# A change to a kernel

A Trainium2 kernel in Tile. Each change is traced through the code before it is run; then its result is given, and at the end why.

## The inputs

From the reference program:

~~~python
D_MODEL = 1024
BATCH = 1
SEQ = 2048
DEPTH = 2
N_A_LAYERS = DEPTH // 2
N_B_LAYERS = DEPTH - N_A_LAYERS
CHUNK = 128
A_EXPAND = 2
A_WIDTH = A_EXPAND * D_MODEL
A_GROUPS = 16
A_GROUP_DIM = A_WIDTH // A_GROUPS
HEAD_DIM = 64
N_Q_HEADS = D_MODEL // HEAD_DIM
N_KV_HEADS = max(1, N_Q_HEADS // 8)
Q_PER_KV = N_Q_HEADS // N_KV_HEADS
B_WIDTH = N_Q_HEADS * HEAD_DIM
KV_WIDTH = N_KV_HEADS * HEAD_DIM
WINDOW = 128
ROPE_THETA = 10000.0
EPS = 1e-5
kernel_name = "yoco_gmlp_swa_sink_hybrid"
_drawn_inputs = setup_inputs
def setup_inputs(seed: int = 0) -> dict:
    key = jax.random.key(seed)
    ks = jax.random.split(key, 20)
    f32 = jnp.float32
    nrm = lambda k, shp, sc: jax.random.normal(k, shp, f32) * sc
    return {
        "x": nrm(ks[0], (BATCH, SEQ, D_MODEL), 1.0),
        "a_norm_g": 1.0 + nrm(ks[1], (N_A_LAYERS, D_MODEL), 0.02),
        "a_w_in": nrm(ks[2], (N_A_LAYERS, D_MODEL, 3 * A_WIDTH), D_MODEL ** -0.5),
        "a_ln_g": 1.0 + nrm(ks[3], (N_A_LAYERS, A_WIDTH), 0.02),
        "a_ln_b": nrm(ks[4], (N_A_LAYERS, A_WIDTH), 0.02),
        "a_ws": nrm(ks[5], (N_A_LAYERS, A_GROUPS, CHUNK, CHUNK), 0.5 * CHUNK ** -0.5),
        "a_bs": 1.0 + nrm(ks[6], (N_A_LAYERS, A_GROUPS, CHUNK), 0.02),
        "a_w_out": nrm(ks[7], (N_A_LAYERS, A_WIDTH, D_MODEL), 0.5 * A_WIDTH ** -0.5),
        "kv_norm_g": 1.0 + nrm(ks[8], (D_MODEL,), 0.02),
        "w_kv": nrm(ks[9], (D_MODEL, 2 * KV_WIDTH), D_MODEL ** -0.5),
        "b_kv": nrm(ks[10], (2 * KV_WIDTH,), 0.02),
        "b_norm_g": 1.0 + nrm(ks[11], (N_B_LAYERS, D_MODEL), 0.02),
        "b_w_in": nrm(ks[12], (N_B_LAYERS, D_MODEL, 2 * B_WIDTH), D_MODEL ** -0.5),
        "b_bq": nrm(ks[13], (N_B_LAYERS, B_WIDTH), 0.02),
        "b_sinks": nrm(ks[14], (N_B_LAYERS, N_Q_HEADS), 1.0),
        "b_w_out": nrm(ks[15], (N_B_LAYERS, B_WIDTH, D_MODEL), B_WIDTH ** -0.5),
        "final_norm_g": 1.0 + nrm(ks[16], (D_MODEL,), 0.02),
    }
def setup_inputs(seed=0):
    import zlib
    import numpy as np
    out = dict(_drawn_inputs(seed))
    spreads = {}
    factors = {'a_norm_g': 5.861,
     'a_ln_g': 8.0,
     'a_ln_b': 8.0,
     'a_bs': 8.0,
     'kv_norm_g': 8.0,
     'b_kv': 4.956,
     'b_norm_g': 8.0,
     'b_bq': 8.0,
     'b_sinks': 64.0,
     'final_norm_g': 8.179}
    for name, (base, spread) in spreads.items():
        noise = np.random.default_rng([zlib.crc32(name.encode()), seed]).standard_normal(out[name].shape)
        drawn = base * np.exp(spread * noise) if base else spread * noise
        out[name] = __import__('jax').numpy.asarray(drawn.astype(out[name].dtype))
    for name, factor in factors.items():
        out[name] = (out[name] * factor).astype(out[name].dtype)
    return out
~~~

## The kernel

This version passes the check below. Lines that stand in the diff are not repeated here, as marked.

~~~python
# ... lines 1 to 3 stand in the diff
import concourse.bass as bass
import concourse.tile as tile
from concourse import mybir
from concourse._compat import with_exitstack
from concourse.masks import make_identity
F32 = mybir.dt.float32
F32R = mybir.dt.float32r
AF = mybir.ActivationFunctionType
ALU = mybir.AluOpType
P = 128
S = 2048
D = 1024
KD = D // P
TB = 512
NB = S // TB
TT = TB // P
AW = 2048
NJ = AW // P
NQ = 4
HD = 64
RING = 6
EPS = 1e-5
SC = HD ** -0.5
NEG = -3.0e38
# ... lines 28 to 33 stand in the diff
    nc = tc.nc
    V, A, G, PE = nc.vector, nc.scalar, nc.gpsimd, nc.tensor
# ... lines 36 to 42 stand in the diff
    hD = [[dram.tile([P, TB], F32, name=f"h{b}_{k}", tag=f"h{b}_{k}") for k in range(KD)] for b in range(NB)]
    rD = [dram.tile([P, TB], F32, name=f"r{b}", tag=f"r{b}") for b in range(NB)]
    wkvD = [dram.tile([P, 1024], F32, name=f"wkv{i}", tag=f"wkv{i}") for i in range(2)]
    wqgD = [dram.tile([P, 1024], F32, name=f"wqg{i}", tag=f"wqg{i}") for i in range(16)]
    def slot(dt=F32):
        return gen.tile([P, TB], dt, name="s", tag="s")
    def bank():
        return psum.tile([P, 512], F32, name="ps", tag="ps")
    ident = glob.tile([P, P], F32, name="ident")
    make_identity(nc, ident)
    ident_r = glob.tile([P, P], F32R, name="ident_r")
# ... lines 54 to 60 stand in the diff
    g_sb = glob.tile([P, 4, KD], F32, name="g_sb")
    nc.sync.dma_start(g_sb, gains)
    a_g, kv_g, b_g, f_g = (g_sb[:, i, :] for i in range(4))
    def split(hi, lo, src, lo_eng=None):
        A.copy(hi, src)
        (lo_eng or V).tensor_tensor(lo, src, hi.bitcast(F32), ALU.subtract)
    def mm3(ps, ah, al, bh, bl, first, last):
# ... lines 68 to 80 stand in the diff
    def fetch():
        if pos[0] >= len(order):
            return
        raw = wpool.tile([P, 1024], F32, name="w_raw", bufs=W_RAW_BUFS)
        nc.sync.dma_start(raw, order[pos[0]])
        wh = wpool.tile([P, 1024], F32R, name="w_hi")
        wl = wpool.tile([P, 1024], F32R, name="w_lo")
        split(wh, wl, raw)
        pos[0] += 1
        ready.append((wh, wl))
    def weights():
        while len(ready) < LOOKAHEAD:
            if pos[0] >= len(order):
                break
            fetch()
        return ready.popleft()
    def sumsq_step(acc, src):
        sq = slot()
        A.activation(sq, src, AF.Square)
        if acc is None:
# ... lines 101 to 122 stand in the diff
        ws_sb = ac.tile([P, NJ, P], F32, name="ws_sb")
        nc.sync.dma_start(ws_sb, wsT)
        G.affine_select(out=ws_sb, in_=ws_sb, pattern=[[0, NJ], [1, P]], base=0, channel_multiplier=-1,
                        compare_op=ALU.is_ge, fill=0.0)
        lngb_sb = ac.tile([P, 2, NJ], F32, name="lngb_sb")
        nc.sync.dma_start(lngb_sb, lngb)
        ln_g, ln_b = lngb_sb[:, 0, :], lngb_sb[:, 1, :]
        cb = ac.tile([P, NJ, P], F32, name="cb")
        nc.sync.dma_start(cb.rearrange("p j t -> p (j t)"), bs.partition_broadcast(P))
        def load_x(b):
            xr, acc = [], None
            for k in range(KD):
                t = slot()
                nc.sync.dma_start(t, xT[b, k])
# ... lines 137 to 144 stand in the diff
                h = xpool.tile([P, TB], F32R, name="x_hi")
                l = xpool.tile([P, TB], F32R, name="x_lo")
                split(h, l, xr[k])
                xh.append(h)
                xl.append(l)
            return xh, xl
        def make_cb():
            for q in range(4):
                ps = bank()
                PE.matmul(ps, ones, ws_sb[:, 4 * q:4 * q + 4, :], start=True, stop=True)
                for i in range(4):
                    j = 4 * q + i
                    V.scalar_tensor_tensor(cb[:, j, :], ps[:, i * P:(i + 1) * P], ln_b[:, j:j + 1], cb[:, j, :],
                                           ALU.mult, ALU.add)
        pre_jobs = [(wkv[i], wkvD[i], kv_g[:, 4 * i:4 * i + 4], 4) for i in range(2)]
        pre_jobs += [(wqg[i], wqgD[i], b_g[:, 4 * (i % 2):4 * (i % 2) + 4], 4) for i in range(8)]
        pre_jobs += [(wqg[i], wqgD[i], b_g, 8) for i in range(8, 16)]
        def prescale():
            if not pre_jobs:
                return
            src, dst, g, nk = pre_jobs.pop(0)
            w = pre.tile([P, 1024], F32, name="pw")
            nc.sync.dma_start(w, src)
            w3 = w.rearrange("p (k n) -> p k n", k=nk)
            G.tensor_tensor(w3, w3, g[:, :, None].broadcast_to([P, nk, 1024 // nk]), ALU.mult)
            nc.sync.dma_start(dst, w)
        def vphase(xh, xl):
            vt = [[None] * 4 for _ in range(TT)]
            st = [sm.tile([P, 4, 6], F32, name="bst", bufs=8) for _ in range(TT)]
            for cbk in range(4):
                pss = [bank() for _ in range(TT)]
                for u in range(4):
                    wh, wl = weights()
                    wh = wh.rearrange("p (k n) -> p k n", k=2)
                    wl = wl.rearrange("p (k n) -> p k n", k=2)
                    for t in range(TT):
                        for k2 in range(2):
# ... lines 182 to 187 stand in the diff
                    V.bn_stats(st[t][:, cbk, :], v)
                    vt[t][cbk] = v
            for t in range(TT):
                mv = sm.tile([P, 2], F32, name="mv")
                V.bn_aggr(mv, st[t])
                ve = sm.tile([P, 1], F32, name="ve")
                V.tensor_scalar(ve, mv[:, 1:2], EPS, None, ALU.add)
                rs = sm.tile([P, 1], F32, name="rs")
                G.tensor_tensor(rs, ve, neghalf, ALU.pow)
# ... lines 197 to 209 stand in the diff
            psm = bank()
            for t in range(TT):
                PE.matmul(psm[:, t * P:(t + 1) * P], vt[t][j // 4][:, (j % 4) * P:(j % 4 + 1) * P], ws_sb[:, j, :],
                          start=True, stop=True)
            sv = slot()
            V.scalar_tensor_tensor(sv.rearrange("p (c t) -> p c t", c=TT), psm.rearrange("p (c t) -> p c t", c=TT),
                                   ln_g[:, j:j + 1], cb[:, j, None, :].broadcast_to([P, TT, P]), ALU.mult, ALU.add)
            V.tensor_tensor(sv, psu, sv, ALU.mult)
            G.tensor_tensor(sv, sv, sg, ALU.mult)
            h, l = slot(F32R), slot(F32R)
            split(h, l, sv)
            yh.append(h)
            yl.append(l)
        def outproj_a(b, yh, yl):
            acc = None
# ... lines 225 to 266 stand in the diff
    nc.sync.dma_start(bq_sb, bq.partition_broadcast(P))
    bkv_sb = bc.tile([P, 256], F32, name="bkv_sb")
    nc.sync.dma_start(bkv_sb, bkv.partition_broadcast(P))
    sink_sb = bc.tile([P, 16], F32, name="sink_sb")
    nc.sync.dma_start(sink_sb, sinks.partition_broadcast(P))
    kst = bc.tile([P, 2, 2, RING, P], F32R, name="kst")
# ... lines 273 to 297 stand in the diff
        n = nt * nh * HD
        a, bb = slot()[:, :n], slot()[:, :n]
        av, bv = (z.rearrange("p (t h d) -> p t h d", t=nt, h=nh) for z in (a, bb))
        G.tensor_tensor(av, src, cs, ALU.mult)
        V.tensor_tensor(bv, src, sn, ALU.mult)
        a2, b2 = (z.rearrange("p (n f d) -> p n f d", f=2, d=32) for z in (a, bb))
        V.tensor_tensor(a2[:, :, 0, :], a2[:, :, 0, :], b2[:, :, 1, :], ALU.subtract)
        V.tensor_tensor(a2[:, :, 1, :], a2[:, :, 1, :], b2[:, :, 0, :], ALU.add)
        return a
    def natural(ps, t2, t, w2, hh, hl):
        for k in range(KD):
            wh, wl = w2[k // 4]
# ... lines 310 to 344 stand in the diff
        qs = slot()
        V.tensor_tensor(qs.rearrange("p (t n) -> p t n", t=2), ps.rearrange("p (t n) -> p t n", t=2),
# ... lines 347 to 369 stand in the diff
        if c == 0:
            band, m0, halves = slice(0, RING, RING - 1), 2, (cur, prv)
        elif cur == 0:
            band, m0, halves = slice(0, RING, RING - 1), 0, (cur, prv)
        else:
            band, m0, halves = slice(prv, cur + 1), 1, (prv, cur)
        kv = q // 2
        mask = msk[:, m0:m0 + 2, :].rearrange("p a k -> p (a k)")
        mx = sm.tile([P, 4], F32, name="mx")
        den = sm.tile([P, 4], F32, name="den")
        sp = []
        for hp in range(2):
            ps = bank()
            s = slot()
# ... lines 384 to 390 stand in the diff
                h = 2 * hp + h2
                V.tensor_tensor_reduce(s[:, h2 * 256:(h2 + 1) * 256], ps[:, h2 * 256:(h2 + 1) * 256], mask, scale=1.0,
                                       scalar=NEG, op0=ALU.add, op1=ALU.max, accum_out=mx[:, h:h + 1])
            sp.append(s)
        sk = sink_sb[:, 4 * q:4 * q + 4]
        m = sm.tile([P, 4], F32, name="m")
        V.scalar_tensor_tensor(m, mx, SC, sk, ALU.mult, ALU.max)
        nm = sm.tile([P, 4], F32, name="nm")
        V.tensor_scalar(nm, m, -1.0, None, ALU.mult)
        es = sm.tile([P, 4], F32, name="es")
        V.tensor_tensor(es, sk, m, ALU.subtract)
        A.activation(es, es, AF.Exp)
        for h in range(4):
            sh = sp[h // 2][:, (h % 2) * 256:(h % 2 + 1) * 256]
            A.activation(sh, sh, AF.Exp, bias=nm[:, h:h + 1], scale=SC, accum_out=den[:, h:h + 1])
        V.tensor_tensor(den, den, es, ALU.add)
        rd = sm.tile([P, 4], F32, name="rd")
        V.reciprocal(rd, den)
        for h in range(4):
# ... lines 410 to 428 stand in the diff
            for ck in range(2):
                w = vst[:, halves[ck], kv, par:par + 2, :].rearrange("p r d -> p (r d)")
                for x in pT[ck]:
# ... lines 432 to 506 stand in the diff
    x = f("x")[0]
    w_in, w_out = f("a_w_in")[0], f("a_w_out")[0]
    bw_in, bw_out = f("b_w_in")[0], f("b_w_out")[0]
    w_kv = f("w_kv")
    a = {}
    a["xT"] = c(x.reshape(NB, TB, KD, P).transpose(0, 2, 3, 1))
    a["wv"] = c(w_in[:, AW:2 * AW].reshape(4, 2, P, 4, 512).transpose(3, 0, 2, 1, 4)).reshape(16, P, 1024)
    ug = np.stack([w_in[:, :AW], w_in[:, 2 * AW:]])
    a["wug"] = c(ug.reshape(2, KD, P, NJ, P).transpose(3, 0, 2, 1, 4)).reshape(32, P, 1024)
    a["wao"] = c(w_out.reshape(2, 8, P, KD, P).transpose(3, 0, 2, 1, 4)).reshape(16, P, 1024)
    a["wkv"] = c(w_kv.reshape(2, 4, P, 256).transpose(0, 2, 1, 3)).reshape(2, P, 1024)
# ... lines 518 to 524 stand in the diff
    a["gains"] = c(gains.reshape(4, KD, P).transpose(2, 0, 1))
    a["lngb"] = c(np.stack([f("a_ln_g")[0], f("a_ln_b")[0]]).reshape(2, NJ, P).transpose(2, 0, 1))
    a["bq"] = c(f("b_bq")[0])
    a["bkv"] = c(f("b_kv"))
    a["sinks"] = c(f("b_sinks")[0])
    inv = np.power(np.float32(10000.0), -np.arange(0, HD, 2, dtype=np.float32) / np.float32(HD)).astype(np.float32)
    ang = np.arange(S, dtype=np.float32)[:, None] * inv[None, :]
    cs = np.stack([np.cos(ang), np.sin(ang)], axis=1).astype(np.float32)
    cs = np.concatenate([cs, cs], axis=-1)
    a["rot"] = c(cs.reshape(NB, TT, P, 2, HD).transpose(0, 2, 3, 1, 4))
    qi, kj = np.arange(P)[:, None], np.arange(P)[None, :]
    neg = np.float32(NEG)
    mc = np.where(kj <= qi, np.float32(0), neg)
    mp = np.where(kj > qi, np.float32(0), neg)
    a["masks"] = c(np.stack([mc, mp, mc, np.full((P, P), neg)], axis=1).astype(np.float32))
    return a
_INS = ["xT", "wv", "wug", "wao", "wkv", "wqg", "wbo", "wsT", "bs", "gains", "lngb", "bq", "bkv", "sinks",
        "rot", "masks"]
def build(arrays):
    import concourse.bacc as _bacc
    nc = _bacc.Bacc("TRN2", target_bir_lowering=False, num_devices=1)
    args = [nc.dram_tensor(f"in_{n}", arrays[n].shape, F32, kind="ExternalInput").ap() for n in _INS]
    args.append(nc.dram_tensor("out_T", (D, S), F32, kind="ExternalOutput").ap())
    with tile.TileContext(nc) as tc:
        trunk(tc, *args)
    return nc
def kernel(**inputs):
    from concourse.bass_utils import run_bass_kernel_spmd as _run
    arrays = _layout(inputs)
    nc = build(arrays)
    r = _run(nc, [{f"in_{n}": arrays[n] for n in _INS}], core_ids=[0])
    return np.ascontiguousarray(r.results[0]["out_T"].T).reshape(1, S, D)
~~~

## The check

Each version is built for the chip and then run in the instruction-level simulator with its race detector on. The run must end, and the outputs must be finite and agree with the reference within bounds. A version can fail by a data race, a semaphore race, a deadlock, NaN or inf, wrong values, a read of memory that it has not written, or a refusal by the build. The simulator fills memory that was never written with NaN and refuses most reads of bytes that still belong to an earlier tile. Tile gives a tile its slot at its first write; tiles of one tag take their slots in the order in which the code first writes them, while other ready work may be reordered; a deadlock over slots is found when the kernel is built. The race detector takes semaphore waits and drains, with what follows from them, as order. Queue order serves between TensorE's matmuls and transposes, except in the row-tile case below; on another engine it does not order a compute instruction's write after an earlier compute instruction's read, whatever the distance. It also counts as data races, when nothing orders them, two engines on one PSUM bank and 32-partition quadrant, reads included; two matmuls from different row tiles of one tiling mode into one bank and quadrant; and two Pool instructions in which different Q7 cores both read or both write the same 16 partitions, the cores being counted from each operand's start partition. A wait on an engine's compute instruction covers its earlier compute instructions. Most reads of SBUF or PSUM bytes last written under another tensor's name are refused, padding included.

## Change 1, to the kernel above

~~~diff
--- before.py
+++ after.py
@@ -1,3 +1,4 @@
+import heapq
 from collections import deque
 from contextlib import ExitStack
 import numpy as np
@@ -28,6 +29,15 @@
 W_RAW_BUFS = 3
 W_BUFS = 4
 LOOKAHEAD = 3
+GEN_BUFS = 40
+PIECES = "k00 k01 q00 q01 g00 q10 q11 g01 q20 q21 g10 q30 q31 g11 g20 g21 g30 g31".split()
+ATT0 = 10
+ATT_STEP = 1.7
+S_T = 3
+T_PV = 2
+K_T = 3
+Q_T = 3
+HN0 = 37
 @with_exitstack
 def trunk(ctx: ExitStack, tc: tile.TileContext, xT, wv, wug, wao, wkv, wqg, wbo, wsT, bs, gains, lngb,
           bq, bkv, sinks, rot, masks, out):
@@ -36,7 +46,7 @@
     glob = ctx.enter_context(tc.tile_pool(name="glob", bufs=1))
     wpool = ctx.enter_context(tc.tile_pool(name="wpool", bufs=W_BUFS))
     xpool = ctx.enter_context(tc.tile_pool(name="xpool", bufs=8))
-    gen = ctx.enter_context(tc.tile_pool(name="gen", bufs=43))
+    gen = ctx.enter_context(tc.tile_pool(name="gen", bufs=GEN_BUFS))
     sm = ctx.enter_context(tc.tile_pool(name="sm", bufs=6))
     psum = ctx.enter_context(tc.tile_pool(name="psum", bufs=8, space=bass.MemoryType.PSUM))
     dram = ctx.enter_context(tc.tile_pool(name="dram", bufs=1, space=bass.MemoryType.DRAM))
@@ -54,7 +64,7 @@
     V.tensor_copy(ident_r, ident)
     ones = glob.tile([P, P], F32, name="ones")
     V.memset(ones, 1.0)
-    inv_d = glob.tile([P, 1], F32, name="inv_d")
+    inv_d = glob.tile([P, P], F32, name="inv_d")
     V.memset(inv_d, 1.0 / D)
     neghalf = glob.tile([P, 1], F32, name="neghalf")
     V.memset(neghalf, -0.5)
@@ -68,13 +78,30 @@
         PE.matmul(ps, ah, bh, start=first, stop=False)
         PE.matmul(ps, ah, bl, start=False, stop=False)
         PE.matmul(ps, al, bh, start=False, stop=last)
+    now = [0]
+    events = []
+    def at(when, fn):
+        heapq.heappush(events, (when, len(seq), fn))
+        seq.append(0)
+    seq = []
+    def after(n, fn):
+        at(now[0] + n, fn)
+    def half():
+        now[0] += 1
+        while events and events[0][0] <= now[0]:
+            heapq.heappop(events)[2]()
     order = []
     for b in range(NB):
         order += [wv[i] for i in range(16)] + [wug[i] for i in range(32)] + [wao[i] for i in range(16)]
     for b in range(NB):
-        order += [wkvD[0], wkvD[1]]
-        for q in range(NQ):
-            order += [wqgD[2 * q], wqgD[2 * q + 1], wqgD[8 + 2 * q], wqgD[9 + 2 * q]]
+        for p in PIECES:
+            kind, i, j = p[0], int(p[1]), int(p[2])
+            if kind == "k" and j == 0:
+                order += wkvD
+            elif kind == "q" and j == 0:
+                order += wqgD[2 * i:2 * i + 2]
+            elif kind == "g":
+                order.append(wqgD[8 + 2 * i + j])
         order += [wbo[i] for i in range(8)]
     ready = deque()
     pos = [0]
@@ -101,22 +128,53 @@
             return sq
         G.tensor_tensor(acc, acc, sq, ALU.add)
         return acc
-    def rnorm(acc):
+    def rnorm(acc, done, wait=2):
+        def first():
+            ps = bank()
+            PE.matmul(ps, inv_d, acc, start=True, stop=True)
+            dg = slot()
+            d3 = dg.rearrange("p (c t) -> p c t", c=TT)
+            idb = ident[:, None, :].broadcast_to([P, TT, P])
+            V.tensor_tensor(d3, ps.rearrange("p (c t) -> p c t", c=TT), idb, ALU.mult)
+            m4 = sm.tile([P, TT], F32, name="m4")
+            V.tensor_reduce(m4, d3, mybir.AxisListType.X, ALU.add)
+            V.tensor_scalar(m4, m4, EPS, None, ALU.add)
+            r4 = sm.tile([P, TT], F32, name="r4")
+            G.tensor_tensor(r4, m4, neghalf.broadcast_to([P, TT]), ALU.pow)
+            V.tensor_tensor(d3, idb, r4[:, :, None].broadcast_to([P, TT, P]), ALU.mult)
+            def second():
+                ps2 = bank()
+                PE.matmul(ps2, ones, dg, start=True, stop=True)
+                r = slot()
+                A.copy(r, ps2)
+                done(r)
+            after(wait, second) if wait else second()
+        after(wait, first) if wait else first()
+    def proj(xh, xl):
+        wh, wl = weights()
         ps = bank()
-        for c in range(TT):
-            PE.matmul(ps[:, c:c + 1], acc[:, c * P:(c + 1) * P], inv_d, start=True, stop=True)
-        m4 = sm.tile([P, TT], F32, name="m4")
-        V.tensor_scalar(m4, ps[:, 0:TT], EPS, None, ALU.add)
-        r4 = sm.tile([P, TT], F32, name="r4")
-        G.tensor_tensor(r4, m4, neghalf.broadcast_to([P, TT]), ALU.pow)
-        dg = slot()
-        V.tensor_tensor(dg.rearrange("p (c t) -> p c t", c=TT), ident[:, None, :].broadcast_to([P, TT, P]),
-                        r4[:, :, None].broadcast_to([P, TT, P]), ALU.mult)
-        ps2 = bank()
-        PE.matmul(ps2, ones, dg, start=True, stop=True)
-        r = slot()
-        A.copy(r, ps2)
-        return r
+        for k in range(KD):
+            ks = slice(k * P, (k + 1) * P)
+            mm3(ps, wh[:, ks], wl[:, ks], xh[k], xl[k], k == 0, k == KD - 1)
+            if k % 4 == 3:
+                half()
+        return ps
+    def hn_steps(b, hh, hl):
+        box = []
+        def step(k):
+            if not box:
+                r = slot()
+                nc.sync.dma_start(r, rD[b])
+                box.append(r)
+            raw = slot()
+            nc.sync.dma_start(raw, hD[b][k])
+            G.tensor_tensor(raw, raw, box[0], ALU.mult)
+            h = xpool.tile([P, TB], F32R, name="x_hi")
+            l = xpool.tile([P, TB], F32R, name="x_lo")
+            split(h, l, raw)
+            hh.append(h)
+            hl.append(l)
+        return [lambda k=k: step(k) for k in range(KD)]
     with ExitStack() as actx:
         ac = actx.enter_context(tc.tile_pool(name="ac", bufs=1))
         pre = actx.enter_context(tc.tile_pool(name="pre", bufs=2))
@@ -137,8 +195,7 @@
                 xr.append(t)
                 acc = sumsq_step(acc, t)
             return xr, acc
-        def make_xn(xr, acc):
-            r = rnorm(acc)
+        def make_xn(xr, r):
             xh, xl = [], []
             for k in range(KD):
                 V.scalar_tensor_tensor(xr[k], xr[k], a_g[:, k:k + 1], r, ALU.mult, ALU.mult)
@@ -182,6 +239,8 @@
                             k = 2 * u + k2
                             ts = slice(t * P, (t + 1) * P)
                             mm3(pss[t], xh[k][:, ts], xl[k][:, ts], wh[:, k2, :], wl[:, k2, :], k == 0, k == KD - 1)
+                        if t % 2:
+                            half()
                 for t in range(TT):
                     v = slot()
                     A.copy(v, pss[t])
@@ -197,13 +256,6 @@
                 for cbk in range(4):
                     V.tensor_scalar(vt[t][cbk], vt[t][cbk], mv[:, 0:1], rs, ALU.subtract, ALU.mult)
             return vt
-        def proj(xh, xl):
-            wh, wl = weights()
-            ps = bank()
-            for k in range(KD):
-                ks = slice(k * P, (k + 1) * P)
-                mm3(ps, wh[:, ks], wl[:, ks], xh[k], xl[k], k == 0, k == KD - 1)
-            return ps
         def gate(j, vt, psu, psg, yh, yl):
             sg = slot()
             A.activation(sg, psg, AF.Silu)
@@ -225,42 +277,52 @@
             for n in range(KD):
                 xr = slot()
                 nc.sync.dma_start(xr, xT[b, n])
-                w2 = [weights(), weights()]
                 ps = bank()
                 for c in range(NJ):
-                    wh, wl = w2[c // 8]
+                    if c % 8 == 0:
+                        wh, wl = weights()
                     cs = slice((c % 8) * P, (c % 8 + 1) * P)
                     mm3(ps, wh[:, cs], wl[:, cs], yh[c], yl[c], c == 0, c == NJ - 1)
+                    if c % 4 == 3:
+                        half()
                 V.tensor_tensor(xr, ps, xr, ALU.add)
                 nc.sync.dma_start(hD[b][n], xr)
                 acc = sumsq_step(acc, xr)
-            r = rnorm(acc)
-            nc.sync.dma_start(rD[b], r)
+            rnorm(acc, lambda r: nc.sync.dma_start(rD[b], r), 3)
         xr, acc = load_x(0)
-        make_cb()
-        xh, xl = make_xn(xr, acc)
+        got = []
+        rnorm(acc, got.append, 0)
+        xh, xl = make_xn(xr, got.pop())
+        after(8, make_cb)
         for b in range(NB):
             vt = vphase(xh, xl)
             yh, yl = [], []
             pend = None
             for j in range(NJ):
                 psu = proj(xh, xl)
-                psg = proj(xh, xl)
                 if pend:
                     gate(*pend)
+                psg = proj(xh, xl)
                 pend = (j, vt, psu, psg, yh, yl)
                 if j % 3 == 0:
                     prescale()
-                if j == 10 and b + 1 < NB:
-                    nxt = load_x(b + 1)
+                if b + 1 < NB:
+                    if j == 9:
+                        nxt, acc = load_x(b + 1)
+                    if j == 12:
+                        rnorm(acc, got.append, 2)
             gate(*pend)
             if b + 1 < NB:
-                xh, xl = make_xn(*nxt)
+                xh, xl = make_xn(nxt, got.pop())
+            else:
+                while pre_jobs:
+                    prescale()
+                hn0 = ([], [])
+                for k, f in enumerate(hn_steps(0, *hn0)):
+                    after(k + 4, f)
             outproj_a(b, yh, yl)
-        while pre_jobs:
-            prescale()
     bc = ctx.enter_context(tc.tile_pool(name="bc", bufs=1))
-    sgp = ctx.enter_context(tc.tile_pool(name="sgp", bufs=2))
+    qp = ctx.enter_context(tc.tile_pool(name="qp", bufs=2))
     msk = bc.tile([P, 4, P], F32, name="msk")
     nc.sync.dma_start(msk, masks)
     bq_sb = bc.tile([P, D], F32, name="bq_sb")
@@ -273,25 +335,6 @@
     vst = bc.tile([P, RING, 2, 3, HD], F32R, name="vst")
     V.memset(kst[:, :, :, RING - 1, :].bitcast(F32), 0.0)
     V.memset(vst[:, RING - 1].bitcast(F32), 0.0)
-    def load_h(b):
-        raws = []
-        for k in range(KD):
-            t = slot()
-            nc.sync.dma_start(t, hD[b][k])
-            raws.append(t)
-        r = slot()
-        nc.sync.dma_start(r, rD[b])
-        return raws, r
-    def make_hn(raws, r):
-        hh, hl = [], []
-        for k in range(KD):
-            G.tensor_tensor(raws[k], raws[k], r, ALU.mult)
-            h = xpool.tile([P, TB], F32R, name="x_hi")
-            l = xpool.tile([P, TB], F32R, name="x_lo")
-            split(h, l, raws[k])
-            hh.append(h)
-            hl.append(l)
-        return hh, hl
     def rope(src, nh, t0, nt, tab):
         cs = tab[:, 0, t0:t0 + nt, None, :].broadcast_to([P, nt, nh, HD])
         sn = tab[:, 1, t0:t0 + nt, None, :].broadcast_to([P, nt, nh, HD])
@@ -310,35 +353,44 @@
             ks = slice((k % 4) * 256, (k % 4 + 1) * 256)
             ts = slice(t * P, (t + 1) * P)
             mm3(ps[:, t2 * 256:(t2 + 1) * 256], hh[k][:, ts], hl[k][:, ts], wh[:, ks], wl[:, ks], k == 0, k == KD - 1)
-    def kv_block(b, hh, hl, tab):
-        w2 = [weights(), weights()]
-        for tp in range(2):
-            ps = bank()
-            for t2 in range(2):
-                natural(ps, t2, 2 * tp + t2, w2, hh, hl)
-            kvs = slot()
-            kv3 = kvs.rearrange("p (t n) -> p t n", t=2)
-            V.tensor_tensor(kv3, ps.rearrange("p (t n) -> p t n", t=2), bkv_sb[:, None, :].broadcast_to([P, 2, 256]),
-                            ALU.add)
-            c0 = b * TT + 2 * tp
-            kr = rope(kv3[:, :, 0:P].rearrange("p t (h d) -> p t h d", h=2), 2, 2 * tp, 2, tab)
-            kr = kr.rearrange("p (t h d) -> p t h d", t=2, h=2)
+        half()
+    def kv_piece(b, tp, w2, hh, hl, tab):
+        if not w2:
+            w2.extend([weights(), weights()])
+        ps = bank()
+        for t2 in range(2):
+            natural(ps, t2, 2 * tp + t2, w2, hh, hl)
+        kvs = slot()
+        kv3 = kvs.rearrange("p (t n) -> p t n", t=2)
+        V.tensor_tensor(kv3, ps.rearrange("p (t n) -> p t n", t=2), bkv_sb[:, None, :].broadcast_to([P, 2, 256]),
+                        ALU.add)
+        c0 = b * TT + 2 * tp
+        kr = rope(kv3[:, :, 0:P].rearrange("p t (h d) -> p t h d", h=2), 2, 2 * tp, 2, tab)
+        kr = kr.rearrange("p (t h d) -> p t h d", t=2, h=2)
+        kss = []
+        for t2 in range(2):
+            sl = (c0 + t2) % RING
+            ks = slot(F32R).rearrange("p (h s r d) -> p h s r d", h=2, s=2, r=2)
+            src = kr[:, t2, :, None, :].broadcast_to([P, 2, 2, HD])
+            A.copy(ks[:, :, 0], src)
+            V.tensor_tensor(ks[:, :, 1], src, ks[:, :, 0].bitcast(F32), ALU.subtract)
+            kss.append(ks)
+            vsrc = kv3[:, t2, P:2 * P].rearrange("p (h d) -> p h d", h=2)
+            A.copy(vst[:, sl, :, 0, :], vsrc)
+            A.copy(vst[:, sl, :, 2, :], vsrc)
+            V.tensor_tensor(vst[:, sl, :, 1, :], vsrc, vst[:, sl, :, 0, :].bitcast(F32), ALU.subtract)
+        def turn():
             for t2 in range(2):
                 sl = (c0 + t2) % RING
-                ks = slot(F32R).rearrange("p (h s r d) -> p h s r d", h=2, s=2, r=2)
-                src = kr[:, t2, :, None, :].broadcast_to([P, 2, 2, HD])
-                A.copy(ks[:, :, 0], src)
-                V.tensor_tensor(ks[:, :, 1], src, ks[:, :, 0].bitcast(F32), ALU.subtract)
                 pst = bank().bitcast(F32R)
                 for i in range(4):
-                    PE.transpose(pst[:, i * P:(i + 1) * P], ks[:, i // 2, i % 2].rearrange("p r d -> p (r d)"),
+                    PE.transpose(pst[:, i * P:(i + 1) * P], kss[t2][:, i // 2, i % 2].rearrange("p r d -> p (r d)"),
                                  ident_r)
                 A.copy(kst[:, :, :, sl, :], pst.bitcast(F32).rearrange("p (h s k) -> p h s k", h=2, s=2))
-                vsrc = kv3[:, t2, P:2 * P].rearrange("p (h d) -> p h d", h=2)
-                A.copy(vst[:, sl, :, 0, :], vsrc)
-                A.copy(vst[:, sl, :, 2, :], vsrc)
-                V.tensor_tensor(vst[:, sl, :, 1, :], vsrc, vst[:, sl, :, 0, :].bitcast(F32), ALU.subtract)
-    def q_pair(b, q, tp, w2, hh, hl, qT, tab):
+        after(K_T, turn)
+    def q_piece(b, q, tp, w2, hh, hl, qT, tab):
+        if not w2:
+            w2.extend([weights(), weights()])
         ps = bank()
         for t2 in range(2):
             natural(ps, t2, 2 * tp + t2, w2, hh, hl)
@@ -347,23 +399,23 @@
                         bq_sb[:, None, q * 256:(q + 1) * 256].broadcast_to([P, 2, 256]), ALU.add)
         qr = rope(qs.rearrange("p (t h d) -> p t h d", t=2, h=4), 4, 2 * tp, 2, tab)
         qr = qr.rearrange("p (t h d) -> p t h d", t=2, h=4)
+        sts = []
         for t2 in range(2):
             st = slot(F32R).rearrange("p (h s d) -> p h s d", h=4, s=2)
             A.copy(st[:, :, 0, :], qr[:, t2])
             V.tensor_tensor(st[:, :, 1, :], qr[:, t2], st[:, :, 0, :].bitcast(F32), ALU.subtract)
-            pst = bank().bitcast(F32R)
-            for h in range(4):
-                PE.transpose(pst[:, h * P:(h + 1) * P], st[:, h].rearrange("p s d -> p (s d)"), ident_r)
-            t = slot(F32R)
-            A.copy(t, pst.bitcast(F32))
-            qT[2 * tp + t2] = t
-    def g_pair(i, sg, hh, hl):
-        wh, wl = weights()
-        ps = bank()
-        for k in range(KD):
-            ks = slice(k * P, (k + 1) * P)
-            mm3(ps, wh[:, ks], wl[:, ks], hh[k], hl[k], k == 0, k == KD - 1)
-        A.activation(sg[:, i, :], ps, AF.Silu)
+            sts.append(st)
+        def turn():
+            for t2 in range(2):
+                pst = bank().bitcast(F32R)
+                for h in range(4):
+                    PE.transpose(pst[:, h * P:(h + 1) * P], sts[t2][:, h].rearrange("p s d -> p (s d)"), ident_r)
+                t = slot(F32R)
+                A.copy(t, pst.bitcast(F32))
+                qT[4 * q + 2 * tp + t2] = t
+        after(Q_T, turn)
+    def g_piece(i, sg, hh, hl):
+        A.copy(sg[:, i, :], proj(hh, hl))
     def scores(b, q, t, qT):
         c = b * TT + t
         cur, prv = c % RING, (c - 1) % RING
@@ -384,7 +436,7 @@
             for h2 in range(2):
                 h = 2 * hp + h2
                 o = ps[:, h2 * 256:(h2 + 1) * 256]
-                lq = qT[t][:, h * P:(h + 1) * P]
+                lq = qT[4 * q + t][:, h * P:(h + 1) * P]
                 PE.matmul(o, lq, kst[:, kv, 0, band, :], start=True, stop=False)
                 PE.matmul(o, lq, kst[:, kv, 1, band, :], start=False, stop=True)
             for h2 in range(2):
@@ -410,19 +462,21 @@
             sh = sp[h // 2][:, (h % 2) * 256:(h % 2 + 1) * 256]
             G.tensor_scalar(sh, sh, rd[:, h:h + 1], 1.0, ALU.mult, ALU.mult)
         return sp, halves
-    def values(b, q, t, sp, halves, sg):
-        kv = q // 2
+    def turn_p(sp):
         pT = []
         for ck in range(2):
             ps = bank()
             for h in range(4):
-                pos_ = (h % 2) * 2 + h // 2
-                PE.transpose(ps[:, pos_ * P:(pos_ + 1) * P],
+                i = (h % 2) * 2 + h // 2
+                PE.transpose(ps[:, i * P:(i + 1) * P],
                              sp[h // 2][:, (h % 2) * 256 + ck * P:(h % 2) * 256 + (ck + 1) * P], ident)
             h_, l_ = slot(F32R), slot(F32R)
             A.copy(h_, ps)
             V.tensor_tensor(l_, ps, h_.bitcast(F32), ALU.subtract)
             pT.append((h_, l_))
+        return pT
+    def values(q, t, pT, halves, o):
+        kv = q // 2
         po = bank()
         for par in range(2):
             n = 0
@@ -432,75 +486,93 @@
                     PE.matmul(po[:, par * 256:(par + 1) * 256], w, x[:, par * 256:(par + 1) * 256],
                               start=n == 0, stop=n == 3)
                     n += 1
-        o = slot()
-        A.copy(o[0:64, 0:256], po[64:128, 0:256])
-        A.copy(o[64:128, 0:256], po[0:64, 256:512])
-        V.tensor_tensor(o[0:64, 0:256], po[0:64, 0:256], o[0:64, 0:256], ALU.add)
-        V.tensor_tensor(o[64:128, 0:256], po[64:128, 256:512], o[64:128, 0:256], ALU.add)
-        sgv = sg[:, :, t * P:(t + 1) * P]
-        G.tensor_tensor(sgv, sgv, o[:, 0:256].rearrange("p (i q) -> p i q", i=2), ALU.mult)
-    def make_y(sg, yh, yl):
+        ov = o[:, :, t * P:(t + 1) * P]
+        pe, pod = (po[:, i * 256:(i + 1) * 256].rearrange("p (i q) -> p i q", i=2) for i in range(2))
+        A.copy(ov[0:64], pe[64:128])
+        A.copy(ov[64:128], pod[0:64])
+        V.tensor_tensor(ov[0:64], pe[0:64], ov[0:64], ALU.add)
+        V.tensor_tensor(ov[64:128], pod[64:128], ov[64:128], ALU.add)
+    def gated(q, o, sg, yh, yl):
+        A.activation(sg, sg, AF.Silu)
+        G.tensor_tensor(o, o, sg, ALU.mult)
         for i in range(2):
             h, l = slot(F32R), slot(F32R)
-            split(h, l, sg[:, i, :])
-            yh.append(h)
-            yl.append(l)
+            split(h, l, o[:, i, :])
+            yh[2 * q + i], yl[2 * q + i] = h, l
     def outproj_b(b, yh, yl):
-        hf, acc = [], None
-        for n in range(KD):
+        hf, acc = [], [None]
+        def finish(n, ps):
             t = slot()
             nc.sync.dma_start(t, hD[b][n])
-            wh, wl = weights()
-            ps = bank()
-            for c in range(KD):
-                cs = slice(c * P, (c + 1) * P)
-                mm3(ps, wh[:, cs], wl[:, cs], yh[c], yl[c], c == 0, c == KD - 1)
             V.tensor_tensor(t, ps, t, ALU.add)
             hf.append(t)
-            acc = sumsq_step(acc, t)
-        r = rnorm(acc)
-        for n in range(KD):
-            V.scalar_tensor_tensor(hf[n], hf[n], f_g[:, n:n + 1], r, ALU.mult, ALU.mult)
-            nc.sync.dma_start(out[n * P:(n + 1) * P, b * TB:(b + 1) * TB], hf[n])
-    def q_pieces(b, q, hh, hl, qT, sg, tab):
-        box = []
-        def first():
-            box.extend([weights(), weights()])
-            q_pair(b, q, 0, box, hh, hl, qT, tab)
-        return [first, lambda: q_pair(b, q, 1, box, hh, hl, qT, tab), lambda: g_pair(0, sg, hh, hl),
-                lambda: g_pair(1, sg, hh, hl)]
-    hh, hl = make_hn(*load_h(0))
+            acc[0] = sumsq_step(acc[0], t)
+        pss = [bank() for _ in range(4)]
+        for u in range(4):
+            wh, wl = weights()
+            for n in range(4):
+                for c2 in range(2):
+                    c = 2 * u + c2
+                    cs = slice(c2 * 512 + n * P, c2 * 512 + (n + 1) * P)
+                    mm3(pss[n], wh[:, cs], wl[:, cs], yh[c], yl[c], c == 0, c == KD - 1)
+                if n % 2:
+                    half()
+        for n in range(4):
+            finish(n, pss[n])
+        for n in range(4, KD):
+            finish(n, proj(yh, yl))
+        def done(r):
+            for n in range(KD):
+                V.scalar_tensor_tensor(hf[n], hf[n], f_g[:, n:n + 1], r, ALU.mult, ALU.mult)
+                nc.sync.dma_start(out[n * P:(n + 1) * P, b * TB:(b + 1) * TB], hf[n])
+        rnorm(acc[0], done, 2 if b + 1 < NB else 0)
     for b in range(NB):
         tab = slot().rearrange("p (a t d) -> p a t d", a=2, t=TT)
         nc.sync.dma_start(tab, rot[b])
-        kv_block(b, hh, hl, tab)
-        yh, yl = [], []
-        qT, sg = {}, sgp.tile([P, 2, TB], F32, name="sg")
-        for f in q_pieces(b, 0, hh, hl, qT, sg, tab):
-            f()
-        for q in range(NQ):
-            if q + 1 < NQ:
-                qT2, sg2 = {}, sgp.tile([P, 2, TB], F32, name="sg")
-                pieces = q_pieces(b, q + 1, hh, hl, qT2, sg2, tab)
+        hh, hl = hn0
+        qT, yh, yl = {}, {}, {}
+        os_, sgs = {}, {}
+        kvw, qw = [], {q: [] for q in range(NQ)}
+        h0 = now[0]
+        halves_done = [0] * NQ
+        def finish_quad(q, done=halves_done, os_=os_, sgs=sgs, yh=yh, yl=yl):
+            done[q] += 1
+            if done[q] == 2:
+                gated(q, os_[q], sgs[q], yh, yl)
+        def attend(i, b=b, qT=qT, os_=os_, finish_quad=finish_quad):
+            q, t = divmod(i, TT)
+            if t == 0:
+                os_[q] = qp.tile([P, 2, TB], F32, name="o")
+            sp, halves = scores(b, q, t, qT)
+            def second():
+                pT = turn_p(sp)
+                def third():
+                    values(q, t, pT, halves, os_[q])
+                    if t == TT - 1:
+                        finish_quad(q)
+                after(T_PV, third)
+            after(S_T, second)
+        for i in range(16):
+            at(h0 + ATT0 + int(i * ATT_STEP), lambda i=i, f=attend: f(i))
+        if b + 1 < NB:
+            hn0 = ([], [])
+            for k, f in enumerate(hn_steps(b + 1, *hn0)):
+                at(h0 + HN0 + k, f)
+        for p in PIECES:
+            kind, i, j = p[0], int(p[1]), int(p[2])
+            if kind == "k":
+                kv_piece(b, j, kvw, hh, hl, tab)
+            elif kind == "q":
+                q_piece(b, i, j, qw[i], hh, hl, qT, tab)
             else:
-                pieces = []
-                if b + 1 < NB:
-                    nxt = load_h(b + 1)
-            prev = None
-            for t in range(TT):
-                s = scores(b, q, t, qT)
-                if pieces:
-                    pieces.pop(0)()
-                if prev:
-                    values(b, q, t - 1, *prev, sg)
-                prev = s
-            values(b, q, TT - 1, *prev, sg)
-            make_y(sg, yh, yl)
-            if q + 1 < NQ:
-                qT, sg = qT2, sg2
-        if b + 1 < NB:
-            hh, hl = make_hn(*nxt)
+                if j == 0:
+                    sgs[i] = qp.tile([P, 2, TB], F32, name="sg")
+                g_piece(j, sgs[i], hh, hl)
+                if j == 1:
+                    finish_quad(i)
         outproj_b(b, yh, yl)
+    while events:
+        half()
 def _layout(i):
     f = lambda n: np.asarray(i[n], np.float32) if np.asarray(i[n]).dtype == np.float32 else np.asarray(i[n])
     c = np.ascontiguousarray
@@ -518,7 +590,9 @@
     wq = c(bw_in[:, :D].reshape(2, 4, P, 4, 256).transpose(3, 0, 2, 1, 4)).reshape(8, P, 1024)
     wg = c(bw_in[:, D:].reshape(KD, P, KD, P).transpose(2, 1, 0, 3)).reshape(8, P, 1024)
     a["wqg"] = np.concatenate([wq, wg])
-    a["wbo"] = c(bw_out.reshape(KD, P, KD, P).transpose(2, 1, 0, 3)).reshape(8, P, 1024)
+    wo1 = c(bw_out[:, :512].reshape(4, 2, P, 512).transpose(0, 2, 1, 3)).reshape(4, P, 1024)
+    wo2 = c(bw_out[:, 512:].reshape(KD, P, 4, P).transpose(2, 1, 0, 3)).reshape(4, P, 1024)
+    a["wbo"] = np.concatenate([wo1, wo2])
     a["wsT"] = c(f("a_ws")[0].transpose(2, 0, 1))
     a["bs"] = c(f("a_bs")[0].reshape(-1))
     gains = np.stack([f("a_norm_g")[0], f("kv_norm_g"), f("b_norm_g")[0], f("final_norm_g")])
~~~

### Trace

1. Hunks, in order.
- `import heapq` and constants: gen slots 43 to 40, event offsets, `PIECES`.
- `inv_d` grows from [P,1] to [P,P].
- An event heap (`at`, `after`, `half`), and a new weight `order` for the second phase.
- `rnorm` becomes two deferred steps with `tensor_reduce`. `proj` moves outward, and `hn_steps` replaces `load_h`/`make_hn`.
- Phase A: halves in `vphase` and `outproj_a`; `make_cb`, the next `rnorm` and the `hn` loads become events.
- Phase B: pool `qp` (tags `o`, `sg`, 2 slots each) replaces `sgp`; `turn` steps are deferred; `attend` is an event; `outproj_b` holds four banks; `wbo` gets a new layout.

2. SBUF in the second phase, bytes per partition.
- glob: 4×512 + 32 + 128 = 2208. wpool: 12288 + 2×16384 = 45056. xpool: 32768. gen: 40×2048 = 81920.
- sm: eleven tags of 6×32 plus `bst` 8×96 = 2880.
- bc: 2048 + 4096 + 1024 + 64 + 12288 + 9216 = 28736. qp: 4×4096 = 16384.
- The sum is 209952. The Trainium skill puts usable space near 208 KiB, 212992 bytes, so about 3 KiB remain. Phase A holds 24704 in place of 45120, which is less.

3. `rnorm` numerics. `PE.matmul(ps, inv_d, acc, ...)` puts the mean square of token n in every row. Multiplying by `idb` and reducing the innermost axis leaves `m4[p,c]` for token c·128+p. `dg` becomes the diagonal of `r4`, and `ones` spreads it over the rows. Both are fp32 matmuls of 128×128 by 512 columns, one bank each. The V multiply has one PSUM input. Values agree with the removed form.

4. Weight order. `PIECES` makes `order` push two tiles at `k00` and at each `qi0`, and one at each g. Consumers pop the same: `w2.extend([weights(), weights()])` on first use, and one in `proj`. Can wpool's 4 slots jam? After two pops A and B are held and `ready` has C and D: four tiles. The next fetch waits only on A, whose last reader is the adjacent second piece, already traced. In `outproj_b`, `wo1` is (u, p, c2, 512), read at `c2 * 512 + n * P` with c = 2u+c2; `wo2` is (n, p, c, 128), read by `proj`. Both match.

5. Are the DRAM weights written first? `prescale` runs at j = 0,3,...,15, six per block, so 18 jobs end in block 2. `wkvD` is fetched at the end of `outproj_a(3)`. The `rD[3]` write fires 6 halves into the second phase; its read comes in block 2.

6. Event times, relative to `h0`. Each piece gives 2 halves, so the 18 pieces end at 36 and `outproj_b` runs 37 to 52.
- First: `k00` turns at 5, `k01` at 7, `q00` at 9, `q01` at 11. `attend(0)` is at 10 and needs `qT[0]`; `attend(2)` is at 13 and needs `qT[2]` from 11.
- Middle: `attend(8)` is at 10+13 = 23; `q20` turned at 21. `attend(10)` is at 27; `q21` turned at 23.
- Last: `attend(12)` is at 30 (`q30` at 27), `attend(14)` at 33 (`q31` at 29), `attend(15)` at 35; its values come at 40.

7. Does `outproj_b` read `yh[6]` too early? `gated(3)` fires at 40, at the end of u=1. u=3 reads c = 6,7 after half 42. Quad 2 is gated at 33, and u=2 reads it after 40. The dictionary entries exist.

8. xpool and the rings. `hn` steps run at 37 to 44, after `g31` made the last read of `hh` at 36. The first set fires 4 to 11 halves into `outproj_a(3)`, which has 32. The next block's `vst` writes follow half 52, while the old values ended at 40. Slot 5 is still zero when c=0 reads it.

9. qp slots. `sg[2]` is first written at `g20` (half 30) and `sg[0]` was released at 20. `sg[3]` is written near 34, with `sg[1]` released at 28. `o[2]` is written at 28 and `o[3]` at 35; `o[0]` goes at 20, `o[1]` at 28. All four t slices of `o` precede `gated`, which needs `done[q] == 2`.

10. gen slots in phase A, the sharpest place. At j=9 `load_x` finds `yh/yl` 18 and `vt` 8, and adds 8 `xr`, `acc` and one `sq`: 36. Gate 11 starts at 22+8+9 = 39, and `sg` makes 40; `psm` then frees four `vt`. Gate 12 reaches 24+4+8+`dg`+`sv`,`h`,`l` = 40, `sg` being dead. Gate 13 starts at 26+4+8+`r` = 39; `sg` makes 40 and `sv` would be the 41st. Is that a deadlock?

11. The passing code resolves whether later work may pass a slot wait. With 43 slots its gate 14 needed 28+4+9+`sv`,`h`,`l` = 44, so it relied on the ready `psm` matmul of gate 15 to release `vt`. Here the matmuls of j = 14 and 15 need no gen slot. Live banks would be psu13, psm13, psu14, psg14, psu15, psm14, psg15: seven, or eight with psm15; psg13 is free because `sg` was written. After psg15 `xh` is dead, and `make_xn(nxt, got.pop())` needs only xpool slots because `r` is already made. It frees 8 `xr` and `r`. Psm15 frees four `vt`. Gate 15, at 30+9+`sg` = 40, is relieved the same way. The wait clears.

12. gen in phase B. In `outproj_a(3)`: 32, plus `xr`, `acc`, `sq`, box and raw, 37 or so. In `outproj_b`: 16 `yh/yl`, 8 `hf`, and a few more, under 30. Around half 26: about 27 with `sp`, `pT`, `qT` and `sts`.

13. PSUM. Events take banks and drain them inside the event; at most four stay held by `pss` or five around `gate`, in normal order. Events falling inside an accumulation go to other banks, so `first_mm` clears nothing of the open group; the Trainium skill limits that clearing to one bank's zero region. `natural` calls `half()` only after its group has closed.

14. `values`: `ov[0:64]` and `pe[64:128]` are both [64,2,128]; V takes one PSUM and one SBUF input. `make_cb` fires at half 8, before any gate reads `cb`. Heap ties are split by a unique `len(seq)`. The final block's `rnorm` uses wait 0, and `while events` empties the rest.

15. Weighing: no fault was found. The riskiest spot is gate 13's `sv` on a full 40-slot pool, closed by `make_xn(nxt, got.pop())` and the last `psm` being free to run ahead within eight banks. Second is the 3 KiB SBUF margin. The forecast is a pass, with a slot deadlock as the main alternative.

Verdict before the run: it passes the check (chance of passing: 77 in 100).

### Result

The version passed the check.

## Why change 1 passed

A near version read memory that it had not written, or went out of bounds:

~~~text
RuntimeError: Attempt to read data for sbuf tensor sg_11371 (id: 1610) accessed memory that's partially uninitialized
~~~

From that version to this one:

~~~diff
--- before.py
+++ after.py
@@ -35,5 +35,8 @@
 ATT_STEP = 1.7
 S_T = 3
-T_PV = 1
+T_PV = 2
+K_T = 3
+Q_T = 3
+HN0 = 37
 @with_exitstack
 def trunk(ctx: ExitStack, tc: tile.TileContext, xT, wv, wug, wao, wkv, wqg, wbo, wsT, bs, gains, lngb,
@@ -385,5 +388,5 @@
                                  ident_r)
                 A.copy(kst[:, :, :, sl, :], pst.bitcast(F32).rearrange("p (h s k) -> p h s k", h=2, s=2))
-        after(2, turn)
+        after(K_T, turn)
     def q_piece(b, q, tp, w2, hh, hl, qT, tab):
         if not w2:
@@ -411,5 +414,5 @@
                 A.copy(t, pst.bitcast(F32))
                 qT[4 * q + 2 * tp + t2] = t
-        after(2, turn)
+        after(Q_T, turn)
     def g_piece(i, sg, hh, hl):
         A.copy(sg[:, i, :], proj(hh, hl))
@@ -496,6 +499,5 @@
             h, l = slot(F32R), slot(F32R)
             split(h, l, o[:, i, :])
-            yh.append(h)
-            yl.append(l)
+            yh[2 * q + i], yl[2 * q + i] = h, l
     def outproj_b(b, yh, yl):
         hf, acc = [], [None]
@@ -529,9 +531,14 @@
         nc.sync.dma_start(tab, rot[b])
         hh, hl = hn0
-        qT, yh, yl = {}, [], []
+        qT, yh, yl = {}, {}, {}
         os_, sgs = {}, {}
         kvw, qw = [], {q: [] for q in range(NQ)}
         h0 = now[0]
-        def attend(i, b=b, qT=qT, os_=os_, sgs=sgs, yh=yh, yl=yl):
+        halves_done = [0] * NQ
+        def finish_quad(q, done=halves_done, os_=os_, sgs=sgs, yh=yh, yl=yl):
+            done[q] += 1
+            if done[q] == 2:
+                gated(q, os_[q], sgs[q], yh, yl)
+        def attend(i, b=b, qT=qT, os_=os_, finish_quad=finish_quad):
             q, t = divmod(i, TT)
             if t == 0:
@@ -543,5 +550,5 @@
                     values(q, t, pT, halves, os_[q])
                     if t == TT - 1:
-                        gated(q, os_[q], sgs[q], yh, yl)
+                        finish_quad(q)
                 after(T_PV, third)
             after(S_T, second)
@@ -551,5 +558,5 @@
             hn0 = ([], [])
             for k, f in enumerate(hn_steps(b + 1, *hn0)):
-                at(h0 + 37 + k, f)
+                at(h0 + HN0 + k, f)
         for p in PIECES:
             kind, i, j = p[0], int(p[1]), int(p[2])
@@ -562,4 +569,6 @@
                     sgs[i] = qp.tile([P, 2, TB], F32, name="sg")
                 g_piece(j, sgs[i], hh, hl)
+                if j == 1:
+                    finish_quad(i)
         outproj_b(b, yh, yl)
     while events:
~~~

The place that could most easily break is the read of both halves of `sg` in `A.activation(sg, sg, AF.Silu)`. The code decides it: `gated` must be traced after both `g_piece` copies of its quad.

The pieces advance the clock by two halves each, so `g10` ends at 22 and `g11` at 28. `attend(7)` fires at 10+int(11.9) = 21.

In the near version its second step comes at 24 and its third at 25, where `if t == TT - 1` called `gated(1, ...)` directly. Only `sg[:, 0, :]` had been written then, and the message, "partially uninitialized" for an `sg` tensor, fits that. It names no quad; quad 1 of the first block is the likely one. Quad 2 had the same fault: its third step came at 32, inside the second half of `g21`'s `proj`, before the copy.

Raising `T_PV` to 2 moves the two calls to 26 and 33. That would clear quad 2 but not quad 1. The line that holds is `if done[q] == 2:`, reached once from `third`, after `values`, and once from `if j == 1: finish_quad(i)`. Here quad 1 is gated at 28, just after `g11`'s copy.

On a chip. No chip run of this version is shown, and a pass in the simulator leaves that open.

The trace in hindsight. The forecast was right. The event times of step 6, the 209952 bytes of step 2 and the 40-slot counts of step 10 all recount.

Step 9 comes nearest to the deciding point: it names `done[q] == 2` and has `sg[1]` released at 28, but it tests only that the slices of `o` precede `gated`. It never asks whether `g11` has written the second half of `sg[1]` when quad 1's values finish at 26.

The pass settles step 11's doubt over a build deadlock, which rested on the scheduler running `psm` ahead, and step 2's margin.

To carry over. When a kernel's steps are moved onto a timed event queue, compute for each consumer the tick of every producer of its operand, all slices included. Where the ticks alone do not order them, look for a count that does.
